# A change to a kernel

A Trainium2 kernel in raw Bass. Each change is traced through the code before it is run; then its result is given, and at the end why.

## The inputs

From the reference program:

~~~python
D_MODEL = 1024
BATCH = 1
SEQ = 512
DEPTH = 1
N_HEADS = 8
HEAD_DIM = D_MODEL // (2 * N_HEADS)
V_DIM = 2 * HEAD_DIM
ATT_QK_WIDTH = N_HEADS * 2 * HEAD_DIM
ATT_V_WIDTH = N_HEADS * V_DIM
ROPE_DIM = HEAD_DIM // 4
ROPE_THETA = 500000.0
Q_BLOCK = 128
POOL_WINDOWS = (2, 4, 8, 16)
N_POOL_GROUPS = 4
POOL_GROUP_IN = 128
POOL_WIDTH = N_POOL_GROUPS * POOL_GROUP_IN
POOL_GROUP_OUT = D_MODEL // N_POOL_GROUPS
N_BRANCHES = 2
D_FF = 4 * D_MODEL
IN_WIDTH = 2 * ATT_QK_WIDTH + ATT_V_WIDTH + POOL_WIDTH + N_BRANCHES * D_MODEL
RMS_EPS = 1e-6
SB_HEADS = 8
SB_HEAD_DIM = 64
SB_WIDTH = SB_HEADS * SB_HEAD_DIM
CONV_WIDTH = D_MODEL // 2
CONV_K = 3
MEM_LEN = 256
MEM_HEADS = 4
MEM_HEAD_DIM = D_MODEL // MEM_HEADS
FFN_HIDDEN = -(-8 * D_MODEL // (3 * 256)) * 256
EPS = 1e-6
IN_SPLITS = (SB_WIDTH, SB_WIDTH, SB_WIDTH, CONV_WIDTH, CONV_WIDTH, CONV_WIDTH, D_MODEL, D_MODEL)
IN_WIDTH_2 = sum(IN_SPLITS)
_drawn_inputs = setup_inputs
def setup_inputs(seed=0):
    out = dict(first_inputs(seed))
    for name, value in second_inputs(seed + 1).items():
        if name != "x":
            out[name + "_2"] = value
    return out
def setup_inputs(seed=0):
    import zlib
    import numpy as np
    out = dict(_drawn_inputs(seed))
    spreads = {}
    factors = {'lam_k1': 3.373,
     'lam_q2': 3.578,
     'subln_g': 5.017,
     'norm_mem_q_2': 8.0,
     'norm_mem_kv_2': 7.405,
     'norm_ffn_2': 8.0}
    for name, (base, spread) in spreads.items():
        noise = np.random.default_rng([zlib.crc32(name.encode()), seed]).standard_normal(out[name].shape)
        drawn = base * np.exp(spread * noise) if base else spread * noise
        out[name] = __import__('jax').numpy.asarray(drawn.astype(out[name].dtype))
    for name, factor in factors.items():
        out[name] = (out[name] * factor).astype(out[name].dtype)
    return out
~~~

## The kernel

This version passes the check below. Parts that the changes do not touch are left out, as marked.

~~~python
import math
from contextlib import ExitStack
import numpy as np
import concourse.bass as bass
from concourse import mybir
F32 = mybir.dt.float32
F32R = mybir.dt.float32r
I32 = mybir.dt.int32
ALU = mybir.AluOpType
ACT = mybir.ActivationFunctionType
AX = mybir.AxisListType.X
P = 128
# ... lines 13 to 15 left out
HEAD = 64
# ... lines 17 to 26 left out
MEM = 256
# ... lines 28 to 39 left out
ORDER_A = ("q0 k0 q1 k1 q2 k2 q3 k3 u0 a0 b0 q4 k4 q5 k5 w0 u1 a1 b1 q6 k6 q7 k7 w1 a2 b2 u2 a3 b3 a4 u3 w2 b4 a5 b5 "
           "a6 w3 b6 a7 b7")
NAMES_A = {"q": "q", "k": "k", "a": "g0", "b": "g1", "u": "pool", "w": "wp"}
HEADS_A = [(NAMES_A[word[0]], int(word[1])) for word in ORDER_A.split()]
FIRST_A, WAIT_A, PACE_A, BACKLOG = 6, 2, 7, 6
SPARE = -1
FREED_BY = {2: 0, 3: 1, 4: 2, 5: 3, 7: 4}
GROUPS = ((0, 1), (2,), (3,))
RUNS_A = ((0, (2, 1)), (3, (3, 0)))
TURNS_A = ((4, (2,)), (7, (1, 0)), (9, (3,)))
TURNS_LAST = ((4, (2,)), (7, (1, 0, 3)))
PLACE_A = (2, 1, 3, 0)
ISSUE_A = {2: ((0, 1, 0), (1, 2, 0), (0, 1, 1), (1, 2, 1), (0, 1, 2), (1, 2, 2), (0, 2, 0), (1, 1, 0), (0, 2, 1), (1, 1, 1),
               (0, 2, 2), (1, 1, 2)),
           3: ((0, 0, 0), (1, 3, 0), (0, 0, 1), (0, 0, 2), (1, 3, 1), (0, 3, 0), (1, 3, 2), (0, 3, 1), (1, 0, 0), (0, 3, 2),
               (1, 0, 1), (1, 0, 2))}
STAGES_B = (("fail_b", 1), ("weights_b", 2), ("turn_b", 4), ("wt_b", 5))
CLOSING_B = (("pv_b", 6), ("out_b", 7))
PACE_B = 3
ORDER_B = "q0 k0 u0 q1 k1 c0 g0 u1 c1 q2 k2 g1 q3 k3 u2 c2 g2 u3 c3 g3"
NAMES_B = {"q": "qb", "k": "kb", "u": "ub", "c": "gc", "g": "gb"}
# ... lines 61 to 66 stand in the diff
SLOTS, AHEAD = 10, 6
SUM_AT, ADDED, EARLY = (0, 1, 2, 5), 1, 7
PLACES = (0, 3, 1, 2, 0, 2, 0, 1)
# ... lines 70 to 76 stand in the diff
           ("dn", 24): (1, 2, 2, 1, 0, 2, 1, 0)}
FIRST = 288
PARTS = (slice(0, FIRST), slice(FIRST, S))
WIDTHS = (FIRST, S - FIRST)
ADDS = (("mlp", 7), ("c1", 7), ("c2", 7), *(("attn", k) for k in range(1, 8)))
ROWS = 2
def plan():
    u = [("va0", 0, 512), ("va", (0, 0), 512)]
    u += [("va", (h, kp), 1024) for h in range(2) for kp in range(4) if (h, kp) != (0, 0)]
    for kind, i in HEADS_A:
        u.append((kind, i, 256 if kind == "wp" else 1024))
    u += [("wo", n, 1024) for n in range(8)]
    def up(q):
        return [("up", 8 * q + n, 1024) for n in range(8)]
    def down(q):
        return [("dn", 8 * q + n, 1024) for n in range(8)]
    def sevens(p0, p1):
        return [("su", (p, j), S) for p in range(p0, p1) for j in range(7)]
    u += up(0)[0:2 * MID_FIRST] + sevens(MID_FIRST, 8) + down(0) + sevens(8, 12) + down(1) + sevens(12, 16)
    u += [("dn", 8 * q + n, 1024) for n, q in LAST_DOWN]
    u += [("vb", (0, kp), 1024) for kp in range(4)]
# ... lines 98 to 125 left out
class Places:
    def __init__(self, units):
# ... lines 128 to 132 left out
        for v, (name, i, width) in enumerate(units):
# ... lines 134 to 143 left out
            self.slot.append(keys[0])
            self.free_after.append(max(self.last_in_slot.get(k, -1) for k in keys))
            for k in keys:
                self.last_in_slot[k] = v
            if name == "su":
                self.third.append(None)
                self.nth.append(None)
                if i[1] == 0:
                    self.seven_loads(v, i[0])
            else:
# ... lines 154 to 156 left out
                self.third.append(third)
                self.nth.append(self.count[third])
                self.loads.append(("unit", v, third, max(self.plain_held[third], self.pairs_over(third))))
# ... lines 160 to 174 left out
class Order:
# ... lines 176 to 190 left out
    def put(self, *step):
        assert step[0] != "diff_hi" or step[1] == 0 or ("wp", step[1] - 1, 1) in self.emitted
        self.steps.append(step)
        self.emitted.add(step)
    def chain(self, n, *steps):
        self.later(n, "chain", list(steps))
    def one_of_chains(self):
        if self.chains:
            steps = self.chains.pop(0)
            self.put(*steps.pop(0))
            if steps:
                self.chains.append(steps)
# ... lines 203 to 210 left out
    def later(self, n, *step, first=False):
        at = self.jobs.setdefault(self.clock + n, [])
        at.insert(0 if first else len(at), step)
    def tick(self):
        self.clock += 1
        for step in self.jobs.pop(self.clock - 1, ()):
            if step[0] == "chain":
                self.chains.append(step[1])
# ... lines 219 to 226 left out
    def tail_loads(self):
        out, held, n_plain, last_pair = [], {}, 0, 0
        for q, (name, n, part, _) in enumerate(self.items):
            if name == "st" and part == 0:
# ... lines 231 to 238 left out
                else:
                    out.append(("sums", n, 2, behind))
                out.append(("b22", n, 2, behind_2))
                out.append(("pair", n, side, max(behind, held.get(side, 0))))
# ... lines 243 to 246 left out
            elif name != "st" and part == 0:
# ... lines 248 to 251 left out
                out.append((name, n, third, max(held.get(third, 0), last_pair if third == 2 else 0)))
# ... lines 253 to 352 left out
    def bank(self, step):
        self.freed_by.append(step)
# ... lines 355 to 383 left out
    def v_gemm(self, name, half, n_tok, between, ahead=(NW,) * 4):
        for kp in range(4):
# ... lines 386 to 390 left out
            for m in range(n_tok):
                self.put("vmm", u, m)
                for step in between.get((kp, m), ()):
                    self.put(*step)
    def build(self):
# ... lines 396 to 402 left out
        for k in range(8):
# ... lines 404 to 410 left out
            if k >= 2:
                self.put("sq", "attn", k - 2)
# ... lines 413 to 416 left out
        for k in (6, 7):
            self.put("add", "attn", k - 1)
            self.put("sq", "attn", k)
            if k == 6:
                self.split_one()
        self.put("add", "attn", 7)
        self.put("acc_hi", "attn")
        self.put("acc_lo", "attn")
        self.v_gemm("va", 0, 4, {(3, 0): [("lam",)], (3, 2): [("norm", "attn")]}, ahead=(NW, NW, NW, NW - 1))
        between = {(0, 1): [("cols", "attn"), *(("vev", "va", 0, m) for m in range(4))]}
        for k in range(9):
            at = between.setdefault((1 + k // 4, k % 4), [])
            if k < 8:
                at.append(("x_mul", k))
            if k > 0:
                at.append(("x_lo", k - 1))
        self.v_gemm("va", 1, 4, between, ahead=(NW - 1, NW, NW, NW))
        for n, tick in enumerate((0, 1, 3)):
            self.later(tick, "angles", n)
        self.later(5, "sines")
        for m in range(4):
            self.later(2 + m, "vev", "va", 1, m)
        self.heads_a()
        self.close_a()
        self.mlp()
        self.block_b()
# ... lines 443 to 449 stand in the diff
                self.later(o + at, "run_a", h, run[0])
                for i in run:
                    self.later(o + at, "scores_a", h, i)
                for kind, n in (("exp_a", 1), ("weights_a", 2)):
                    for i in run:
                        self.later(o + at + n, kind, h, i)
            for at, turn in TURNS_A if h < 7 else TURNS_LAST:
                for n, kind in enumerate(("turn_a", "wt_a")):
                    for i in turn:
# ... lines 459 to 466 stand in the diff
    def rotate(self, p):
        if p > 0:
            self.later(1, "rot_in", p)
        if p == 0:
            for n, kind in ((2, "rot_raw"), (2, "rot_shuf"), (3, "rot_sin"), (3, "rot_add"), (4, "rot_hi"), (3, "rot_lo"),
                            (3, "rot_out"), (4, "rot_back")):
                self.later(n, kind, p)
        else:
            kinds = ("rot_raw", "rot_shuf", "rot_sin", "rot_add", "rot_hi", "rot_lo", "rot_out")
            for n, kind in enumerate(kinds):
                self.later(2 + n, kind, p)
    def heads_a(self):
        done, gated = {}, {}
        for n, (kind, i) in enumerate(HEADS_A):
            if n == FIRST_A:
                done = self.attention_a(self.clock + WAIT_A)
            if kind in ("q", "k"):
                w = int(kind == "k")
                self.gemm(kind, i, ("qk", i, w))
                self.later(0, "qk", i, w)
# ... lines 487 to 497 left out
            elif kind == "g1":
# ... lines 499 to 503 left out
                if ("wp", i // 2, 1) in self.emitted:
                    self.chain(1, ("mix_y", i))
                    self.merge_a(i, max(done[i] + 1, self.clock + 2))
# ... lines 507 to 512 left out
            else:
# ... lines 514 to 520 left out
                for h in (2 * i, 2 * i + 1):
                    if h in gated:
                        self.chain(2 + h % 2, ("mix_y", h))
                        self.merge_a(h, max(done[h] + 1, self.clock + 4))
# ... lines 525 to 527 left out
    def close_a(self):
# ... lines 529 to 542 left out
        for n in range(8):
# ... lines 544 to 551 left out
            self.put("sq", "mlp", n)
            if n == 4:
                self.prepare_mid(0)
        self.put("add", "mlp", 7)
        self.put("acc_hi", "mlp")
        self.put("acc_lo", "mlp")
    def up(self, f):
        self.gemm("up", f, ("up", f))
    def down(self, q):
        for n in range(8):
            self.residual("dn", 8 * q + n, n, ("residual", "dn", 8 * q + n))
    def down_both(self):
        for n, q in LAST_DOWN:
            step = ("residual", "dn", 24 + n)
            g = self.bank(step) if q == 2 else self.turn_of[step]
            self.tick()
            u = self.unit_of[step] = self.take("dn", 8 * q + n)
            self.put("mm", u, g, 0)
            self.tick()
            self.split_to(u, NW)
            self.settle_units(self.split)
            self.put("mm", u, g, 1)
            if q == 2:
                continue
            self.put(*step)
            self.put("sq", "c1", n)
# ... lines 578 to 587 stand in the diff
            for n, kinds in enumerate((("h",), ("a_hi", "s13"), ("s2", "s4"), ("a_lo", "s_hi"), ("s_lo",))):
                for kind in kinds:
                    self.later(start + 5 * kt + n, kind, 1, kt)
    def prepare_mid(self, start):
        for kt, at in enumerate(STARTS_MID):
            for n, kinds in enumerate((("hx",), ("s13",), ("s2", "s4", "s_hi"), ("s_lo",))):
                for kind in kinds:
                    self.later(start + at + n, kind, 0, kt)
    def up_out(self, f):
        self.put("up", f)
        self.put("up_sq", f)
        self.later(0, "up_hi", f)
        self.later(1, "up_lo", f, first=True)
    def seven_up(self, p):
        f = MID + p
        for j in range(7):
            self.tick()
            if j == 0:
                for n, kind in ((3, "one_out"), (3, "w_less"), (3, "v_less"), (4, "c22"), (5, "c11"), (6, "c12"), (6, "relu_b"),
                                (7, "c21"), (7, "square_b"), (7, "relu_a"), (8, "hi_b"), (8, "square_a"), (9, "lo_b"),
                                (9, "hi_a"), (10, "lo_a")):
                    self.later(n, kind, f)
            self.put("seventh", f, j, self.take("su", (p, j)))
    def mlp(self):
        for f in range(2 * MID_FIRST):
# ... lines 613 to 621 stand in the diff
            if q < 2:
                self.down(q)
        self.down_both()
    def attention_b(self, start):
        for t in range(12):
            p, g = t // 3, t % 3
            o = start + t * PACE_B - self.clock
            self.later(o, "scores_b", p, g)
            for kind, n in STAGES_B:
                self.later(o + n, kind, p, g)
            if g == 2:
# ... lines 633 to 639 stand in the diff
                at.append(("xn_mul", k))
            if k > 0:
                at.append(("xn_lo", k - 1))
        between[2, 3].append(("cols", "mix"))
        self.v_gemm("vb", 0, 4, between)
        for m in range(4):
            self.later((1, 1, 3, 3)[m], "vev", "vb", 0, m)
        self.later(4, "norm2b")
        for k in range(8):
            self.later(8 + 3 * k, "scale_x", k)
        self.put("mask_b")
        evac = {"qb": ("qk_b", 0), "kb": ("qk_b", 1), "ub": ("conv_u",), "gc": ("conv_g",), "gb": ("conv_y",)}
        for name, p in PAIRS_B:
            step = (evac[name][0], p, *evac[name][1:])
            self.gemm(name, p, step)
            self.later(0, *step)
            if name in ("qb", "kb"):
                self.later(0, "stack", p, int(name == "kb"))
            if (name, p) == ("kb", 0):
                self.attention_b(self.clock + 5)
            elif name == "gc":
# ... lines 661 to 678 left out
        for k in range(8):
            self.later(4 + k, "sq", "mem", k)
            self.later(20 + k, "mem_split", k)
        self.later(17, "norm", "mem")
# ... lines 683 to 688 left out
    def memory(self):
        for n in range(8):
            self.residual("mx", n, n, ("residual", "mx", n))
            self.put("xsplit", 3, n)
            self.put("sq", "mq", n)
        for n in range(8):
            self.gemm("km", n, ("km", n))
            self.put("km", n)
            if n == 3:
                self.put("acc_hi", "mq")
                self.put("acc_lo", "mq")
            elif n == 4:
                self.put("norm", "mq")
            elif n == 5:
                self.put("newton", "mq")
# ... lines 704 to 733 left out
        for n in range(8):
# ... lines 735 to 741 left out
            self.put("sq", "ffn", n)
# ... lines 743 to 753 left out
    def pair(self, f):
        self.plain("fg", f, ("fg", f))
        if f == 0:
            self.put("acc_hi", "ffn")
            self.put("acc_lo", "ffn")
            self.put("norm", "ffn")
# ... lines 760 to 780 left out
    def ffn(self):
# ... lines 782 to 793 left out
        for n in range(HALVED):
            self.residuals("f2", (n,))
            self.put("sq", "fin", n)
# ... lines 797 to 801 left out
        beside = {4: [("norm_half", 0), ("mean", 0), ("refine", 0)], 5: [("out", 0, 0)],
# ... lines 803 to 810 left out
        self.put("refine", 1)
# ... lines 812 to 816 left out
        n, at = 0, {}
# ... lines 818 to 823 left out
        prev, at = None, {}
# ... lines 825 to 829 left out
def program(nc, a, out):
    order = Order()
    steps, units, unit_of, turn_of, freed_by = order.steps, order.units, order.unit_of, order.turn_of, order.freed_by
    tally, before = order.tally, order.before
# ... lines 834 to 838 left out
    with ctx:
# ... lines 840 to 974 left out
        def sq_tiles(name):
            h, l, k = {"mlp": (Vh, Vl, 7), "c1": (XGh, XGl, 7), "c2": (XGh, XGl, 6)}.get(name, (QKh, QKl, 7))
            return h[:, k, :], l[:, k, :]
        STAT = {"attn": (F[:, 0, :], (F[:, 1, :], F[:, 2, :], T[:, 3, :], T[:, 4, :])), "mlp": (F[:, 0, :], (F[:, 1, :], F[:, 2, :])),
                "c1": (F[:, 0, :], (F[:, 1, :], T[:, 3, :])), "c2": (T[:, 0, :], (T[:, 1, :], T[:, 2, :])),
                "mem": (Z[0], (Z[1], Z[2])), "mq": (F[:, 0, :], (F[:, 1, :], F[:, 2, :])),
# ... lines 981 to 983 left out
        NORM = {"attn": (RB[:, :], T[:, 6, :], T[:, 7, :]), "mlp": (RB[:, :], T[:, 0, :], T[:, 1, :]),
                "mem": (Z[3], Z[4], Z[5]), "mq": (RB[:, :], T[:, 4, :], T[:, 5, :]),
# ... lines 986 to 1004 left out
        sq_done, acc_done = sem("sq_done"), sem("acc_done")
        SQN = tally("sq")
        ACC = tally("sq", but=[("sq", n, 0) for n in STAT])
        sq_hi, sq_lo = sem("sq_hi"), sem("sq_lo")
        SQH = tally("acc_hi")
        oq_hi, oq_lo = sem("oq_hi"), sem("oq_lo")
        OQH = tally("sq_a")
        sum_done, ms_done, r_exp, r_done = sem("sum_done"), sem("ms_done"), sem("r_exp"), sem("r_done")
        NRM = tally("norm", "norm2", "norm2b", "norm_half")
        SUM, n = {}, 0
        for step in steps:
            if step[0] in ("norm", "norm2", "norm_half"):
                n += 1 + (step[0] == "norm2")
# ... lines 1018 to 1101 left out
        prep_act, prep_dve, seven_act, seven_dve, t_sum = (sem(n) for n in (
            "prep_act", "prep_dve", "seven_act", "seven_dve", "t_sum"))
        PREP_ACT, PREP_DVE = tally("hx", "s_hi", "a_hi"), tally("h", "s13", "s2", "s4", "s_lo", "a_lo")
# ... lines 1105 to 1138 left out
        def _(e):
            cst = a["cst"]
            for step in steps:
# ... lines 1142 to 1174 left out
                elif kind == "fetch":
# ... lines 1176 to 1182 left out
                    if name == "sums":
                        b = b_tiles(n)
                        if n == DIRECT:
                            e.wait_ge(r_done, NRM["norm", "ffn"])
                        elif n == DIRECT + 1:
                            e.wait_ge(prep_dve, PREP_DVE["s_lo", 1, 3])
# ... lines 1189 to 1196 left out
                elif kind == "stack":
# ... lines 1198 to 1200 left out
                    c0, c1 = slice(0, HEAD), slice(HEAD, P)
                    e.wait_ge(qkb_hi, QKB["qk_b", p, w])
                    e.wait_ge(g_empty, EMPTY["qk_b", p, w])
                    if w == 0:
                        e.dma_start(q[0][c0].bitcast(F32), QKh[c0, s, :].bitcast(F32)).then_inc(d_qs, 16)
                        e.dma_start(q[0][c1].bitcast(F32), QKl[c0, s, :].bitcast(F32)).then_inc(d_qs, 16)
                        e.dma_start(q[1][c0].bitcast(F32), QKh[c1, s, :].bitcast(F32)).then_inc(d_qs, 16)
                        e.dma_start(q[1][c1].bitcast(F32), QKl[c1, s, :].bitcast(F32)).then_inc(d_qs, 16)
                    else:
                        e.dma_start(kh[1][c0].bitcast(F32), QKh[c1, s, :].bitcast(F32)).then_inc(d_ks, 16)
                        e.dma_start(kl[1][c0].bitcast(F32), QKl[c1, s, :].bitcast(F32)).then_inc(d_ks, 16)
                        e.dma_start(kh[1][c1].bitcast(F32), QKh[c1, s, :].bitcast(F32)).then_inc(d_ks, 16)
                        e.dma_start(kl[1][c1].bitcast(F32), QKl[c1, s, :].bitcast(F32)).then_inc(d_ks, 16)
                        e.wait_ge(d_ks, BEFORE[d_ks.name] + 64 * (p + 1))
                        e.dma_start(kh[0][c1].bitcast(F32), QKh[c0, s, :].bitcast(F32)).then_inc(d_ks0, 16)
                        e.dma_start(kl[0][c1].bitcast(F32), QKl[c0, s, :].bitcast(F32)).then_inc(d_ks0, 16)
# ... lines 1217 to 1268 left out
        def _(e):
# ... lines 1270 to 1363 left out
            v_free = {("va", 1, 0): (lam_exp, 1), ("va", 1, 1): (ms_done, NRM["norm", "attn"]),
# ... lines 1365 to 1370 left out
            m_free = {"mlp": (ss_ln, 8), "mem": (ob_lo, PVB["pv_b", 3]), "mq": (ms_done, NRM["norm", "mem"]),
# ... lines 1372 to 1388 left out
            for step in steps:
# ... lines 1390 to 1437 left out
                elif kind == "seventh":
# ... lines 1439 to 1445 left out
                    if j == 0:
# ... lines 1447 to 1450 left out
                        elif second:
                            e.wait_ge(ms_done, NRM["norm", "mlp" if mid else "ffn"])
# ... lines 1453 to 1482 left out
                    for kt in range(4):
                        at = slice(kt * P, (kt + 1) * P)
                        hi, lo = left_of(j, kt, (XGh, XGl) if mid else (Vh, Vl))
                        if first and j == 0:
                            e.wait_ge(prep_dve, PREP_DVE["s_lo", 0 if mid else 1, kt])
                        elif first and j == 2 and not mid:
                            e.wait_ge(prep_dve, PREP_DVE["a_lo", 1, kt])
# ... lines 1490 to 1509 left out
                elif kind == "norm_half":
                    half = arg[0]
                    hs = PARTS[half]
                    if half == 0:
                        e.wait_ge(ms_done, NRM["norm", "ffn"])
# ... lines 1515 to 1556 left out
                elif kind == "norm":
# ... lines 1558 to 1560 left out
                    if ("acc_hi", arg[0]) in SQH:
                        e.wait_ge(sq_hi, SQH["acc_hi", arg[0]])
                        mm(norm_bank(arg[0]), ONE[:, :], sq_tiles(arg[0])[0], start=True)
                        e.wait_ge(sq_lo, SQH["acc_hi", arg[0]])
                        mm(norm_bank(arg[0]), ONE[:, :], sq_tiles(arg[0])[1], stop=True).then_inc(sum_done, 1)
                    else:
                        e.wait_ge(acc_done, ACC["sq", arg[0], 7])
                        e.matmul(norm_bank(arg[0])[:, 0:n], ONEF, acc, start=True, stop=True).then_inc(sum_done, 1)
                elif kind == "norm2":
                    e.wait_ge(seven_dve, SEVEN_DVE["c12", MID + 15])
                    for name, bank in (("c1", M[:, :]), ("c2", O[:, :])):
                        h, l = sq_tiles(name)
                        e.wait_ge(sq_hi, SQH["acc_hi", name])
                        mm(bank, ONE[:, :], h, start=True)
                        e.wait_ge(sq_lo, SQH["acc_hi", name])
                        mm(bank, ONE[:, :], l, stop=True).then_inc(sum_done, 1)
                elif kind == "cols":
                    if arg[0] == "attn":
                        e.wait_ge(r_done, NRM["norm", "attn"])
                        e.wait_ge(d_id, 16)
                    else:
                        e.wait_ge(r_done, NRM["norm2",])
# ... lines 1583 to 1699 left out
                elif kind == "pv_b":
                    p = arg[0]
                    for c, bank in enumerate((O, M)):
                        if p > 0:
                            e.wait_ge(ob_lo, 2 * p - 1 + c)
                        elif c == 0:
                            e.wait_ge(v_lo, VEV["vev", "vb", 0, 3])
                            e.wait_ge(ms_done, NRM["norm2",])
# ... lines 1708 to 1745 left out
                elif kind == "pv_m":
                    h = arg[0]
                    for dd in range(2):
# ... lines 1749 to 1752 left out
                        elif h == 0:
                            e.wait_ge(ms_done, NRM["norm", "mq"])
# ... lines 1755 to 1769 left out
        def _(e):
# ... lines 1771 to 1777 left out
            def root(ms, r, n, power=-0.5):
                table(ACT.Ln)
                e.wait_ge(ms_done, n)
                e.activation(r, ms, ACT.Ln).then_inc(ln_done, 1)
                e.wait_ge(ln_done, n)
                e.activation(r, r, ACT.Exp, scale=power).then_inc(r_exp, 1)
            x_of = {"mlp": "wo", "mq": "mx", "ffn": "om", "fin": "f2"}
            for step in steps:
# ... lines 1786 to 1831 left out
                elif kind == "xn_mul":
                    k = arg[0]
                    e.wait_ge(xn_mul, 9 + k)
                    if k == 0:
                        e.wait_ge(sum_done, SUM["norm2",])
                    hi(XGh[:, k, :], F[:, k % 2, :]).then_inc(xn_hi, 1)
                elif kind == "sq":
# ... lines 1839 to 1843 left out
                    elif name == "c1":
                        e.wait_ge(dn_added, ADDED_DN[24 + k])
                    elif name == "c2":
# ... lines 1847 to 1851 left out
                    if k == 0:
                        if name == "mlp":
                            e.wait_ge(pd_lo, 4)
                        elif name in ("c1", "c2"):
                            e.wait_ge(w_lo, unit("su", (15, 6)))
                            e.wait_ge(z_lo, len(UP))
                        elif name == "mq":
                            e.wait_ge(mb_lo, MB["merge_b", 7])
                        elif name == "ffn":
                            e.wait_ge(r_done, NRM["norm", "mq"])
                        elif name == "fin":
                            e.wait_ge(r_done, NRM["norm", "ffn"])
                            table(ACT.Ln)
                    if k > len(sqs):
                        e.wait_ge(acc_done, ACC["sq", name, k - len(sqs)])
# ... lines 1867 to 1871 left out
                elif kind == "norm":
                    r, ms, _ = NORM[arg[0]]
                    if arg[0] == "mem":
                        r, ms = r[:, 0:MEM], ms[:, 0:MEM]
                    root(ms, r, NRM[step], -1.0 if arg[0] == "mlp" else -0.5)
                elif kind == "norm2":
                    root(T[:, 4, :], RB[:, :], NRM[step])
                elif kind == "norm2b":
                    root(T[:, 4, :], RB1, NRM[step])
# ... lines 1881 to 1936 left out
                elif kind == "pool_in":
                    g = arg[0]
                    if g == 0:
                        e.wait_ge(r_done, NRM["norm", "attn"])
                        e.wait_ge(acc_done, ACC["sq", "attn", 7])
# ... lines 1942 to 1995 left out
                elif kind == "acc_hi":
                    e.wait_ge(acc_done, ACC["sq", arg[0], 7])
# ... lines 1998 to 2049 left out
                elif kind in ("hi_a", "hi_b"):
                    f, w = arg[0], int(kind == "hi_b")
                    n = 2 * (f - MID) + w
                    if n == 9:
                        e.wait_ge(pv_done, PV["pv_a", 7])
                        e.wait_ge(r_done, NRM["norm", "mlp"])
# ... lines 2056 to 2084 left out
                elif kind == "fail_b":
# ... lines 2086 to 2089 left out
                    if t == 0:
                        e.wait_ge(r_done, NRM["norm2b",])
# ... lines 2092 to 2207 left out
                elif kind == "hx":
                    section, kt = arg
                    e.wait_ge(g_empty, EMPTY["residual", "wo", 4 + kt])
                    if kt > 0:
                        e.wait_ge(prep_dve, PREP_DVE["s4", 0, kt - 1])
# ... lines 2213 to 2215 left out
                elif kind == "s_hi":
                    section, kt = arg
                    e.wait_ge(prep_dve, PREP_DVE["s4", section, kt])
                    hi(sums_to(0, kt), sums_of(section)).then_inc(prep_act, 1)
                elif kind == "a_hi":
                    section, kt = arg
                    h0, h1 = halves_of(section, kt)
                    e.wait_ge(prep_dve, PREP_DVE["h", section, kt])
                    hi(Vh[:, kt, 0:HALF_S], h0[:, 0:HALF_S])
                    hi(Vh[:, 4 + kt, :], h1).then_inc(prep_act, 1)
                elif kind == "one_out":
                    n = TURN7[arg[0]]
                    if n > 0:
                        e.wait_ge(seven_dve, SEVEN_DVE["c22", pairs[n - 1]])
                    else:
                        e.wait_ge(z_lo, UP[2 * MID_FIRST - 1])
                    e.wait_ge(*seven_done(arg[0], 2))
                    hi(ONE_OUT, SC[:, n % 2, 0:HALF_S]).then_inc(seven_act, 1)
                elif kind == "c11":
                    f = arg[0]
                    if f >= MID:
# ... lines 2237 to 2243 stand in the diff
                    e.wait_ge(*seven_done(f, 4))
                    e.activation(T[:, f % 2, 0:HALF_S], SC[:, TURN7[f] % 2, 0:HALF_S], ACT.Relu if f >= MID else ACT.Silu).then_inc(
                        seven_act, 1)
                elif kind == "silu":
                    f = arg[0]
                    e.wait_ge(seven_dve, SEVEN_DVE["c21", f])
                    e.activation(T[:, f % 2, HALF_S:S], T[:, f % 2, HALF_S:S], ACT.Silu).then_inc(seven_act, 1)
                elif kind == "fg":
                    f = arg[0]
                    table(ACT.Silu)
                    e.wait_ge(g_empty, EMPTY[step])
                    e.activation(T[:, f % 2, :], T[:, f % 2, :], ACT.Silu).then_inc(s_silu, 1)
                elif kind in ("fu", "z_hi"):
                    f = arg[0]
                    q, c = f // 8, f % 8
                    if c == 0 and q == 0:
                        e.wait_ge(unit_done, unit("om", 7))
                    elif c == 0 and q == 1:
                        e.wait_ge(i_done, taken("fu", DIRECT - 1))
                    elif c == 0:
                        e.wait_ge(i_done, taken("f0", 7))
                    e.wait_ge(u_done, FU[f])
                    hi(fbuf[q % 2][0][:, c, :], T[:, 2 + f % 2, :]).then_inc(ff_hi, 1)
                elif kind == "sq_half":
# ... lines 2268 to 2272 left out
                    elif half == 0:
                        e.wait_ge(acc_done, ACC["sq", "fin", n - 2])
                    e.activation(F[:, 1 + n % 2, hs], X[:, n, hs], ACT.Square).then_inc(fh_sq, 1)
                elif kind == "scaled":
# ... lines 2277 to 2280 left out
                    if n < HALVED:
                        e.wait_ge(sq_done, SQN["sq", "fin", n])
# ... lines 2283 to 2285 left out
                elif kind == "norm_half":
# ... lines 2287 to 2289 left out
                    e.wait_ge(ln_done, NRM[step])
                    e.activation(RB[:, hs], RB[:, hs], ACT.Exp, scale=-0.5).then_inc(r_exp, 1)
        @block.gpsimd
        def _(e):
            for step in steps:
                kind, arg = step[0], step[1:]
                if kind == "sq" and arg[1] > 0 and arg not in ADDS:
                    acc, sqs = STAT[arg[0]]
                    e.wait_ge(sq_done, SQN[step])
                    if arg[1] > 1:
                        e.wait_ge(acc_done, ACC["sq", arg[0], arg[1] - 1])
                    e.tensor_tensor(acc, acc, sqs[arg[1] % 2], ALU.add).then_inc(acc_done, 1)
# ... lines 2302 to 2316 left out
                elif kind == "sq_half" and arg[0] < 7:
# ... lines 2318 to 2322 left out
                    elif half == 0:
                        e.wait_ge(acc_done, ACC["sq", "fin", n - 1])
                    e.tensor_tensor(F[:, 0, hs], F[:, 0, hs], F[:, 1 + n % 2, hs], ALU.add).then_inc(fh_acc, 1)
        @block.vector
        def _(e):
# ... lines 2328 to 2332 left out
            def refine(ms, r, tmp):
                n_root[0] += 1
                e.wait_ge(r_exp, n_root[0])
                e.tensor_tensor(tmp, r, r, ALU.mult).then_inc(r_sq, 1)
                e.wait_ge(r_sq, 2 * n_root[0] - 1)
                e.scalar_tensor_tensor(tmp, tmp, -0.5, ms, ALU.mult, ALU.mult).then_inc(r_sq, 1)
                e.wait_ge(r_sq, 2 * n_root[0])
                e.scalar_tensor_tensor(r, tmp, 1.5, r, ALU.add, ALU.mult).then_inc(r_done, 1)
            def refine_square(ms, r, tmp):
                n_root[0] += 1
                e.wait_ge(r_exp, n_root[0])
                e.scalar_tensor_tensor(tmp, ms, -1.0, r, ALU.mult, ALU.mult).then_inc(r_sq, 2)
                e.wait_ge(r_sq, 2 * n_root[0])
                e.scalar_tensor_tensor(r, tmp, 2.0, r, ALU.add, ALU.mult).then_inc(r_done, 1)
            n_win = 0
            for step in steps:
                kind, arg = step[0], step[1:]
                if kind in ("split", "plain_lo"):
                    v = arg[0]
                    c = units[v][2]
                    e.wait_ge(w_hi, v + 1)
                    wh, wl = w_tile(v)
                    lo(wl, raw_tile(places.third[v])[:, 0:c], wh).then_inc(w_lo, 1)
                elif kind == "split_lo":
                    v = arg[0]
                    p, j = units[v][1]
                    e.wait_ge(w_hi, v + 1)
                    wh, wl = w_tile(v)
                    lo(wl, b_tiles(MID + p)[SEVEN[j]], wh).then_inc(w_lo, 1)
                elif kind == "ones":
                    e.memset(ONEF, 1.0).then_inc(ones_set, 1)
                elif kind == "add":
                    acc, sqs = STAT[arg[0]]
                    e.wait_ge(sq_done, SQN[("sq",) + arg])
                    if arg[1] > 1:
                        e.wait_ge(acc_done, ACC["sq", arg[0], arg[1] - 1])
                    e.tensor_tensor(acc, acc, sqs[arg[1] % len(sqs)], ALU.add).then_inc(acc_done, 1)
                elif kind == "xsplit" and arg == (0, 0):
                    e.wait_ge(d_gain, 16)
                    e.wait_ge(d_x[0], 16)
                    e.tensor_scalar(MGh[:, 0, :], X[:, 0, :], gain(G_ATTN, 0), None, ALU.mult).then_inc(x_first, 1)
                elif kind == "x_first_lo":
                    e.wait_ge(x_first, 1)
                    lo(MGl[:, 0, :], X[:, 0, :], MGh[:, 0, :], gain(G_ATTN, 0)).then_inc(x_lo, 1)
                elif kind == "xsplit":
                    st, k = arg
                    e.wait_ge(x_hi, XSH[step])
                    h_, l_ = {0: (MGh, MGl), 2: (QKh, QKl)}.get(st, (XGh, XGl))
                    lo(l_[:, k, :], X[:, k, :], h_[:, k, :], gain(GAINS[st], k)).then_inc(x_lo, 1)
                elif kind == "half_gains":
                    e.memset(EPSC, P * EPS).then_inc(eps_set, 1)
                    e.wait_ge(d_gain, 16)
                    c = G_SUB
                    e.tensor_scalar(GN[:, c:c + 1], GN[:, c:c + 1], 0.5 * SUB * math.sqrt(P), None, ALU.mult).then_inc(
                        half_gain, 1)
                    c = G_PS
                    e.tensor_scalar(GN[:, c:c + 8], GN[:, c:c + 8], 0.5, None, ALU.mult).then_inc(half_gain, 1)
                    c = G_OUT
                    e.tensor_scalar(GN[:, c:c + 8], GN[:, c:c + 8], math.sqrt(P), None, ALU.mult).then_inc(half_gain, 1)
                elif kind == "x_mul":
                    k = arg[0]
                    if k == 0:
                        e.wait_ge(r_done, NRM["norm", "attn"])
                        e.wait_ge(sq_done, SQN["sq", "attn", 7])
# ... lines 2397 to 2403 left out
                elif kind == "xn_mul":
                    k = arg[0]
                    if k == 0:
                        e.wait_ge(r_done, NRM["norm2",])
                    elif k >= 2:
                        e.wait_ge(xn_lo, 7 + k)
                    e.scalar_tensor_tensor(F[:, k % 2, :], X[:, k, :], gain(G_MIX, k), RB[:, :], ALU.mult,
                                           ALU.mult).then_inc(xn_mul, 1)
                elif kind == "xn_lo":
                    k = arg[0]
                    e.wait_ge(xn_hi, 9 + k)
                    lo(XGl[:, k, :], F[:, k % 2, :], XGh[:, k, :]).then_inc(xn_lo, 1)
                elif kind == "sq_lo":
                    h = arg[0]
                    e.wait_ge(oq_hi, OQH["sq_a", h])
                    lo(MGl[:, h, :], head_of(h), MGh[:, h, :]).then_inc(oq_lo, 1)
                elif kind == "acc_lo":
                    e.wait_ge(sq_hi, SQH["acc_hi", arg[0]])
                    lo(sq_tiles(arg[0])[1], STAT[arg[0]][0], sq_tiles(arg[0])[0]).then_inc(sq_lo, 1)
                elif kind == "norm":
                    r, ms, tmp = NORM[arg[0]]
                    n = MEM if arg[0] == "mem" else S
                    r, ms, tmp = r[:, 0:n], ms[:, 0:n], tmp[:, 0:n]
                    if arg[0] == "mlp":
# ... lines 2428 to 2441 stand in the diff
                    e.tensor_scalar(T[:, 6, hs], M[:, hs], P / D, P * EPS, ALU.mult, ALU.add).then_inc(ms_done, 1)
                elif kind == "refine":
                    hs = PARTS[arg[0]]
                    e.wait_ge(ms_done, NRM["norm_half", arg[0]])
                    refine(T[:, 6, hs], RB[:, hs], T[:, 7, hs])
                elif kind == "norm2":
                    e.wait_ge(w_hi, unit("su", (15, 6)))
                    e.wait_ge(sum_done, SUM[step] - 1)
                    e.tensor_scalar(T[:, 6, :], M[:, :], EPS / D, EPS * EPS, ALU.mult, ALU.add).then_inc(n2_step, 1)
                    e.wait_ge(sum_done, SUM[step])
                    e.wait_ge(n2_step, 1)
                    e.scalar_tensor_tensor(T[:, 4, :], O[:, :], 1.0 / D, T[:, 6, :], ALU.mult, ALU.add).then_inc(ms_done, 1)
                    refine(T[:, 4, :], RB[:, :], T[:, 5, :])
                elif kind == "norm2b":
                    e.wait_ge(r_done, NRM["norm2",])
                    e.tensor_scalar(T[:, 4, :], T[:, 6, :], 1.0 / EPS, None, ALU.mult).then_inc(ms_done, 1)
                    refine(T[:, 4, :], RB1, T[:, 5, :])
                elif kind == "cols":
                    e.wait_ge(col_sum, COL[step])
                    e.tensor_copy(RC, cols_bank(arg[0])[:, 0:4]).then_inc(col_done, 1)
                elif kind == "lam_prod":
# ... lines 2463 to 2627 left out
                elif kind == "residual":
# ... lines 2629 to 2639 left out
                    if name == "dn":
                        if i == 0:
                            e.wait_ge(r_done, NRM["norm", "mlp"])
# ... lines 2643 to 2660 left out
                elif kind == "scale_x":
                    k = arg[0]
                    if k == 0:
                        e.wait_ge(r_done, NRM["norm2b",])
# ... lines 2665 to 2750 left out
                elif kind == "mem_split":
                    k = arg[0]
                    y = Z[k % 2 + 4]
                    if k == 0:
                        e.wait_ge(r_done, NRM["norm", "mem"])
# ... lines 2756 to 2765 left out
                elif kind == "qm":
                    c = arg[0]
                    tq = T[:, 4 + c % 2, :]
                    if c == 0:
                        e.wait_ge(r_done, NRM["norm", "mq"])
# ... lines 2771 to 2801 left out
                elif kind == "fg":
                    f = arg[0]
                    if f == 0:
                        e.wait_ge(r_done, NRM["norm", "ffn"])
# ... lines 2806 to 2838 left out
                elif kind == "tile_sum":
# ... lines 2840 to 2847 left out
                    elif i == 1 and section == 1:
                        e.wait_ge(prep_dve, PREP_DVE["a_lo", 1, 2])
                    elif i == 1:
                        e.wait_ge(sq_lo, SQH["acc_hi", "mlp"])
# ... lines 2852 to 2875 left out
                elif kind == "h":
                    section, kt = arg
                    if kt == 0:
                        e.wait_ge(r_done, NRM["norm", ("mlp", "ffn")[section]])
                    elif kt >= 2:
                        e.wait_ge(prep_dve, PREP_DVE["a_lo", section, kt - 2])
                    for at, k in zip(halves_of(section, kt), (kt, 4 + kt)):
                        t = e.scalar_tensor_tensor(at, X[:, k, :], gain((G_MLP, G_FFN)[section], k), RB[:, :], ALU.mult, ALU.mult)
                    t.then_inc(prep_dve, 1)
                elif kind == "s13":
# ... lines 2886 to 2890 left out
                    else:
                        e.wait_ge(prep_dve, PREP_DVE["h", 1, kt])
                    if kt > 0:
                        e.wait_ge(prep_dve, PREP_DVE["s_lo", section, kt - 1])
                    e.tensor_tensor(sums[:, 0, :], h1[:, HALF_S:S], h0[:, HALF_S:S], ALU.subtract)
                    e.tensor_tensor(sums[:, 2, :], h0[:, 0:HALF_S], h0[:, HALF_S:S], ALU.subtract).then_inc(prep_dve, 1)
                elif kind == "s2":
                    section, kt = arg
                    e.wait_ge(prep_dve, PREP_DVE["s13", section, kt])
                    e.tensor_tensor(sums_of(section)[:, 1, :], sums_of(section)[:, 0, :], halves_of(section, kt)[0][:, 0:HALF_S], ALU.add).then_inc(prep_dve, 1)
                elif kind == "s4":
                    section, kt = arg
                    e.wait_ge(prep_dve, PREP_DVE["s2", section, kt])
                    e.tensor_tensor(sums_of(section)[:, 3, :], sums_of(section)[:, 1, :], halves_of(section, kt)[1][:, 0:HALF_S],
                                    ALU.subtract).then_inc(prep_dve, 1)
                elif kind == "s_lo":
                    section, kt = arg
                    e.wait_ge(prep_act, PREP_ACT["s_hi", section, kt])
                    lo(sums_to(1, kt), sums_of(section), sums_to(0, kt)).then_inc(prep_dve, 1)
                elif kind == "a_lo":
# ... lines 2911 to 2914 left out
                    lo(Vl[:, 4 + kt, :], h1, Vh[:, 4 + kt, :]).then_inc(prep_dve, 1)
# ... lines 2916 to 2921 left out
                        wh, wl = WH[:, s // 2, :], WL[:, s // 2, :]
                    else:
                        wh, wl = (w[:, s - 6:s - 4, :].rearrange("p a s -> p (a s)") for w in (WTh, WTl))
                    e.wait_ge(i_hi, q + 2)
                    lo(wl, RAW[:, third, :], wh).then_inc(i_lo, 2)
                elif kind == "w_less":
                    f = arg[0]
                    if TURN7[f] > 0:
                        e.wait_ge(seven_dve, SEVEN_DVE["c21", pairs[TURN7[f] - 1]])
                    e.wait_ge(seven_act, SEVEN_ACT["one_out", f])
                    e.wait_ge(*seven_done(f, 1))
                    e.tensor_tensor(W_LESS, TP[:, 0, 0:HALF_S], ONE_OUT, ALU.subtract).then_inc(seven_dve, 1)
                elif kind == "v_less":
                    n = TURN7[arg[0]]
                    e.wait_ge(seven_dve, SEVEN_DVE["w_less", pairs[n]])
                    e.tensor_tensor(ONE_OUT, W_LESS, OM[n % 2][:, 0:HALF_S], ALU.subtract).then_inc(seven_dve, 1)
                elif kind == "c22":
                    f = arg[0]
                    e.wait_ge(seven_dve, SEVEN_DVE["v_less", f])
                    if f >= MID:
# ... lines 2942 to 2948 stand in the diff
                    e.wait_ge(*seven_done(f, 3))
                    e.tensor_tensor(T[:, 2 + f % 2, HALF_S:S], ONE_OUT, TP[:, 1, 0:HALF_S], ALU.subtract).then_inc(seven_dve, 1)
                elif kind == "c12":
                    f = arg[0]
                    e.wait_ge(*seven_done(f, 5))
                    e.tensor_tensor(T[:, 2 + f % 2, 0:HALF_S], W_LESS, OM[TURN7[f] % 2][:, 0:HALF_S], ALU.subtract).then_inc(seven_dve, 1)
                elif kind == "c21":
                    f = arg[0]
                    if f >= MID:
# ... lines 2958 to 2964 stand in the diff
                    e.tensor_tensor(T[:, f % 2, HALF_S:S], TP[:, 1, 0:HALF_S], W_LESS, ALU.subtract).then_inc(seven_dve, 1)
                elif kind == "z_mul":
                    f = arg[0]
                    s_, u_ = T[:, f % 2, :], T[:, 2 + f % 2, :]
                    if f < DIRECT:
                        e.wait_ge(s_silu, f + 1)
                        e.wait_ge(g_empty, EMPTY["fu_out", f])
                    else:
                        e.wait_ge(seven_act, SEVEN_ACT["c11", f])
                        e.wait_ge(seven_act, SEVEN_ACT["silu", f])
                        e.wait_ge(seven_dve, SEVEN_DVE["c12", f])
                    e.tensor_tensor(u_, u_, s_, ALU.mult).then_inc(u_done, 1)
                elif kind == "z_lo":
                    f = arg[0]
                    e.wait_ge(ff_hi, FU[f])
                    zh, zl = fbuf[f // 8 % 2]
                    lo(zl[:, f % 8, :], T[:, 2 + f % 2, :], zh[:, f % 8, :]).then_inc(ff_lo, 1)
                elif kind == "res_half":
                    n, half = arg
                    hs = PARTS[half]
                    if half == 0:
# ... lines 2986 to 2990 left out
                elif kind == "out":
                    n, half = arg
                    hs, k = PARTS[half], ROWS
                    if n == 0:
                        e.wait_ge(r_done, NRM["norm_half", half])
# ... lines 2996 to 3072 left out
~~~

## The check

Each version is built for the chip and then run in the instruction-level simulator with its race detector on. The run must end, and the outputs must be finite and agree with the reference within bounds. A version can fail by a data race, a semaphore race, a deadlock, NaN or inf, wrong values, a read of memory that it has not written, or a refusal by the build. The simulator fills memory that was never written with NaN and refuses most reads of bytes that still belong to an earlier tile.

## Change 1, to the kernel above

~~~diff
--- before.py
+++ after.py
@@ -61,6 +61,7 @@
 PAIRS_B = [(NAMES_B[word[0]], int(word[1])) for word in ORDER_B.split()]
 CLOSING_A = (("pv_a", 11), ("sq_a", 12), ("sq_lo", 13), ("ss_a", 14), ("rs_a", 15), ("op_a", 16))
 CLOSING_LAST = (("pv_a", 9), ("sq_a", 10), ("sq_lo", 10), ("ss_a", 11), ("rs_a", 12), ("op_a", 13))
+SOONER_A = (1, 3)
 WARM = 10
 HALVED = 4
 DIRECT = 6
@@ -70,7 +71,6 @@
 HALF_S = S // 2
 LAST_DOWN = ((0, 2), (1, 2), (0, 3), (1, 3), *((n, q) for n in range(2, 8) for q in (2, 3)))
 STARTS_MID = (0, 5, 7, 9)
-NORM_AT = 2
 MID, MID_FIRST, MID_PAIRS = 100, 2, 14
 AHEAD_M = 6
 RAW_MLP = {("up", 0): (0, 1, 2, 1), ("dn", 0): PLACES, ("dn", 8): PLACES, ("dn", 16): (0, 3, 0, 0, 2, 1, 0, 2),
@@ -443,7 +443,7 @@
         self.memory()
         self.ffn()
     def attention_a(self, start):
-        done = {}
+        done, sooner = {}, []
         for h in range(8):
             o = start + h * PACE_A - self.clock
             for at, run in RUNS_A:
@@ -459,8 +459,13 @@
                         self.later(o + at + n, kind, h, i)
             closing = CLOSING_A if h < 7 else CLOSING_LAST
             for kind, n in closing:
-                self.later(o + n - ((kind, h) == ("sq_lo", 6)), kind, h)
+                if kind == "sq_lo" and h in SOONER_A:
+                    sooner.append((o + n - 1, h))
+                else:
+                    self.later(o + n - ((kind, h) == ("sq_lo", 6)), kind, h)
             done[h] = self.clock + o + closing[-1][1]
+        for n, h in sooner:
+            self.later(n, "sq_lo", h)
         return done
     def merge_a(self, h, at):
         self.chain(at - self.clock, ("mix_o", h), ("sum_a", h), ("sum_hi", h), ("sum_lo", h))
@@ -578,10 +583,9 @@
             self.put("final_a", n)
             self.put("sq", "c2", n)
             if n == 7:
-                for name in ("c1", "c2"):
-                    self.put("add", name, 7)
-                    self.put("acc_hi", name)
-                    self.put("acc_lo", name)
+                for kind, at in (("add", (7,)), ("acc_hi", ()), ("acc_lo", ())):
+                    for name in ("c1", "c2"):
+                        self.put(kind, name, *at)
             self.put("xsplit", 2, n)
     def prepare_sums(self, start):
         for kt in range(4):
@@ -613,9 +617,9 @@
             if f == 1:
                 self.sevens_from = self.clock + 1
             self.up(f)
-            if f == NORM_AT:
-                self.put("norm", "mlp")
             self.up_out(f)
+        self.put("norm", "mlp")
+        self.later(3, "newton", "mlp")
         for q, (p0, p1) in enumerate(((MID_FIRST, 8), (8, 12), (12, 16))):
             for p in range(p0, p1):
                 self.seven_up(p)
@@ -633,7 +637,7 @@
                 for kind, n in CLOSING_B:
                     self.later(o + n, kind, p)
     def block_b(self):
-        between = {(1, 0): [("norm2",)]}
+        between = {(0, 3): [("norm2",)]}
         for k in range(9):
             at = between.setdefault((1 + k // 4, k % 4), [])
             if k < 8:
@@ -2237,7 +2241,7 @@
                         if f >= MID + MID_FIRST + 2:
                             e.wait_ge(z_lo, UP[2 * (f - MID) - 4])
                         else:
-                            e.wait_ge(prep_dve, PREP_DVE["s_lo", 0, 3])
+                            e.wait_ge(r_done, NRM["norm", "mlp"])
                     else:
                         table(ACT.Silu)
                         e.wait_ge(u_done, FU[f - 2])
@@ -2428,14 +2432,12 @@
                         e.wait_ge(prep_dve, PREP_DVE["s4", 0, 3])
                     e.wait_ge(sum_done, SUM[step])
                     e.tensor_scalar(ms, norm_bank(arg[0])[:, 0:n], 1.0 / D, EPS, ALU.mult, ALU.add).then_inc(ms_done, 1)
-                    if arg[0] == "mlp":
-                        refine_square(ms, r, tmp)
-                    elif arg[0] != "mq":
+                    if arg[0] not in ("mlp", "mq"):
                         refine(ms, r, tmp)
                 elif kind == "newton":
                     r, ms, tmp = NORM[arg[0]]
                     e.wait_ge(ms_done, NRM["norm", arg[0]])
-                    refine(ms, r, tmp)
+                    (refine_square if arg[0] == "mlp" else refine)(ms, r, tmp)
                 elif kind == "mean":
                     hs = PARTS[arg[0]]
                     e.wait_ge(ln_done, NRM["norm_half", arg[0]])
@@ -2942,7 +2944,7 @@
                         if f >= MID + MID_FIRST + 2:
                             e.wait_ge(z_hi, UP[2 * (f - MID) - 3])
                         else:
-                            e.wait_ge(prep_dve, PREP_DVE["s_lo", 0, 3])
+                            e.wait_ge(r_done, NRM["norm", "mlp"])
                     else:
                         e.wait_ge(ff_hi, FU[f - 2])
                         e.wait_ge(ff_lo, FU[f - 2])
@@ -2958,7 +2960,7 @@
                         if f >= MID + MID_FIRST + 2:
                             e.wait_ge(z_lo, UP[2 * (f - MID) - 4])
                         else:
-                            e.wait_ge(prep_dve, PREP_DVE["s_lo", 0, 3])
+                            e.wait_ge(r_done, NRM["norm", "mlp"])
                     else:
                         e.wait_ge(u_done, FU[f - 2])
                     e.wait_ge(*seven_done(f, 6))
~~~

### Trace

1. Hunks in order.
 - `SOONER_A` is a new constant.
 - `NORM_AT` goes.
 - `attention_a`: `sq_lo` of heads 1 and 3 moves one tick earlier, registered after everything else (`MGl`, `oq_hi`, `oq_lo`).
 - `down_both`: `add`, `acc_hi`, `acc_lo` of c1 and c2 are interleaved (`acc_done`, `sq_hi`, `sq_lo`, `F[:, 0]`, `T[:, 0]`, `XGh`/`XGl` 6 and 7).
 - `mlp`: `norm mlp` moves behind the last of the four ups, and a `newton mlp` step comes 3 ticks later (`T[:, 0]`, `T[:, 1]`, `RB`, bank M, `r_exp`, `r_sq`, `r_done`).
 - `block_b`: `norm2` goes from (1, 0) to (0, 3).
 - `c11`, `c22`, `c21` of the first two pairs wait on `r_done` instead of `prep_dve`.
 - DVE `norm` and `newton`: the square refinement changes place.

2. `sq_lo` for heads 1 and 3. With key offsets from `start`, head 1 has o = 7, so `sq_a` is at 19 and `sq_lo` moves from 20 to 19. Head 3 has o = 21, so both land at 33. Is `sq_lo` still behind its `sq_a`? The `sooner` loop runs after the head loop, so it appends behind `sq_a` in the same list. The other `sq_lo` keys are 13, 27, 41, 48, 54 (head 6) and 59 (head 7), so the sequence 13, 19, 27, 33, 41, 48, 54, 59 stays increasing and `oq_lo` still counts heads in order. The data wait `e.wait_ge(oq_hi, OQH["sq_a", h])` stands, and its producer is earlier in the list. This closes.

3. `norm mlp` and `newton mlp`. `MID_FIRST` is 2, so the loop runs f = 0..3. DVE `norm` waits for `PREP_DVE["s4", 0, 3]`, which was already emitted at f = 2 in the passing version, so at f = 3 it lies further back. Call the clock c at `later(3, ...)`. The ticks of pair 2 pop c, c+1, c+2, c+3 at j = 0..3, so `newton` is emitted before seventh 3. `one_out`, `w_less` and `v_less` get key c+4, `c22` c+5, `c11` c+6. Does any `r_done` wait of `c22` sit ahead of its own increment on DVE? No: `newton` at c+3 precedes it.

4. Root counters. `refine_square` takes the next `n_root` value. No other root is emitted between `norm mlp` and `newton mlp`, so `r_exp`, `r_sq` (one increment of 2) and `r_done` keep the order of `NRM`. `newton` waits for `ms_done` and then `r_exp`. ACT's `root` with power -1.0 sits at the `norm` step and waits for `ms_done` and its own `ln_done`; DVE gives `ms_done` needing only ACT steps that stand earlier in ACT's queue, such as `acc_hi` and `hx`. There is no cycle.

5. T tiles. `ms` is `T[:, 0, :]` and `tmp` is `T[:, 1, :]`; they now live until `newton`. `c11` of pairs 102 and 103 writes `T[:, 0]` and `T[:, 1]`, and waits for `r_done`, incremented by the last refinement instruction. The old wait on `s_lo` also protected the sums. `s_lo` of (0, 3) has a key one above `s4`, and at least one tick of f = 3 follows, so it precedes `newton` on DVE. The Trainium skill states that the VectorE queue is strict FIFO, so `r_done` covers it. Where `up` itself keeps its values is left out.

6. Bank M. `seventh` of the second pair waits `ms_done` of `norm mlp`, and PE's `norm` step precedes it in PE order. This closes on that printed wait.

7. `norm2` at (0, 3). The `xn_mul` list starts at (1, 0), so `norm2` still comes first. Its waits (`seven_dve` for `c12` of `MID + 15`, `sq_hi`, `sq_lo`, `w_hi` of su (15, 6)) all name steps emitted before `v_gemm`.

8. `down_both`, facts. The pairs of `sq` steps per n are c1 n, then c2 n. `ACC = tally("sq", ...)` counts these in step order. Let m = ACC[c1, 6]; then c2,6 is m+1, c1,7 is m+2, c2,7 is m+3. GpSimd does c1,6 and c2,6 (`arg not in ADDS`). DVE does both k = 7 adds. All increment the one semaphore `acc_done`.

9. Old order. DVE `add c1 7` waits `acc_done >= m` and can increment before GpSimd's c2,6 does. Then `acc_lo c1` waits for `sq_hi`, from ACT's `acc_hi c1`, which waits for `acc_done >= m+2`. Only c2,6 and c1,7 together can reach m+2. So `add c2 7` ran when c2,6 was known to be finished.

10. New order. `add c1 7` is followed on DVE directly by `add c2 7`, whose waits are `sq_done` of c2,7 and `acc_done >= ACC["sq", "c2", 6]`, which is m+1. Take GpSimd just past c1,6, so the count is m. DVE adds c1,7 and the count is m+1 by DVE's own increment. The wait of `add c2 7` passes while GpSimd may still be in `acc = acc + sqs[0]` of c2,6 on `T[:, 0, :]`. DVE then reads and writes `T[:, 0, :]`.

11. Can another wait order it? `sq c2 7` on ACT waits, by `k > len(sqs)` with two tiles, for ACC[c2, 5] = m-1; `sq c1 7` waits ACC[c1, 5] = m-2. Neither reaches c2,6. `acc_hi c1` waiting for m+2 can likewise now be met by c1,7 with c2,7, or by c1,7 with c2,6. The producers behind `dn_added` and `final_a` are left out; if GpSimd made one of them for n = 7, its queue order would supply the edge. No printed line shows that.

12. The tiles of the interleaved steps: `acc_hi` c1 writes `XGh[:, 7]`, c2 writes `XGh[:, 6]`; `SQH` keeps c1 before c2, and `acc_lo` follows in the same order. The interleave brings no further conflict there.

13. Weighing. The moved norm, `sq_lo` and `norm2` close on printed waits. The interleaved adds leave a wait for m+1 on `acc_done` that either GpSimd's c2,6 or DVE's own c1,7 can meet, with an unordered access to `T[:, 0, :]` behind it. The forecast is a semaphore race at `add c2 7`, the data race on the accumulator being its consequence. The unseen GpSimd lines are the main doubt.

Verdict before the run: it fails with a semaphore race (chance of passing: 36 in 100).

### Result

The version failed with a semaphore race.

~~~text
SemaphoreRace: DVE (I-16997) waits for semaphore $135 acc_done >= 26, which can be met by Pool (I-14915) (incremented it to 26) and also by DVE (I-16994) (incremented it to 27): on hardware the wait may pass after either.
~~~

## Trying a fix

Steps 8 to 10 found it: `acc_done >= 26` is m+1, Pool's I-14915 is c2,6, and DVE's I-16994 is c1,7, shown reaching 27. The repair tried here counts both before `add c2 7`. `ACC["sq", "c1", 7]` is m+2 and keeps the interleaving.

~~~diff
--- before.py
+++ after.py
@@ -2369,5 +2369,7 @@
                     acc, sqs = STAT[arg[0]]
                     e.wait_ge(sq_done, SQN[("sq",) + arg])
-                    if arg[1] > 1:
+                    if arg == ("c2", 7):
+                        e.wait_ge(acc_done, ACC["sq", "c1", 7])
+                    elif arg[1] > 1:
                         e.wait_ge(acc_done, ACC["sq", arg[0], arg[1] - 1])
                     e.tensor_tensor(acc, acc, sqs[arg[1] % len(sqs)], ALU.add).then_inc(acc_done, 1)
~~~

The count m+2 needs both GpSimd's c2,6 and DVE's c1,7, and both are issued without needing c2,7, so no cycle arises. The increment of c2,7 then follows everything that `acc_hi c1` counts, which keeps that wait at m+2 sound. No count changes. The remaining risk is a second fault hidden behind this one, in the moved `norm mlp` or `norm2`, whose neighbours are partly left out. Chance of passing: 83 in 100.

The patched version passed the check.

The run confirms that the new count satisfies the check; the patched version was not run on a chip. The patch cures the fault: `add c2 7` cannot pass before GpSimd's c2,6 has finished. The second add now also waits for the first to complete; the accumulator `T[:, 0, :]` does not need that, but the shared count does. The interleaving and the rest of the change stay. Counting both adds is one repair and not the only one: the old step order in `down_both` gave the order too.

## Why change 1 failed

The rule is that a wait on a counting semaphore orders a producer only if its count cannot be reached without that producer. It comes from the check's message, whose words are "can be met by". In the kernel before the change, `acc_lo c1` stood between the two adds on DVE, and its wait for `sq_hi` supplied that order.

The result on a chip could be wrong: the Trainium skill's page "Trainium Architecture — The Big Picture" says that engines synchronise only through semaphores and that unsynced access is a real hazard. A lost or mixed sum depends on timing; this was not run.

The trace in hindsight. The forecast was right. Step 10 decided it, step 9 named the protection that the reordering removed, and step 11 correctly found that the tile-reuse waits do not reach c2,6.

The doubt left in step 11, whether unseen GpSimd lines order c2,6, is settled by the message: either increment can meet the wait. Step 6 rests on the left-out definition of `second`. The moved `norm`, `newton`, `sq_lo` and `norm2` stand unchanged in the patched version, whose pass agrees with steps 2 to 7.

To carry over. When steps that share one counting semaphore are reordered, check for each wait whether an increment that it does not count, and that is ordered neither after the wait nor after the increments that it counts, can now help to reach its value first, and what wait in between used to prevent that.
